# A change to a kernel

A Trainium2 kernel in Tile. Each change is traced through the code before it is run; then its result is given, and at the end why.

## The inputs

From the reference program:

~~~python
D_MODEL = 1024
BATCH = 1
SEQ = 1024
DEPTH = 2
N_MIXERS = 2
N_GLA = (DEPTH + 1) // 2
N_DIFF = DEPTH // 2
GLA_HEADS = 4
GLA_DK = D_MODEL // 2
GLA_DV = D_MODEL
GLA_HK = GLA_DK // GLA_HEADS
GLA_HV = GLA_DV // GLA_HEADS
GLA_GATE_RANK = 16
GLA_TAU = 16.0
GLA_CHUNK = 64
DIFF_HEADS = 8
DIFF_HEAD_DIM = D_MODEL // (2 * DIFF_HEADS)
Q_BLOCK = 128
D_FF = -(-8 * D_MODEL // (3 * 256)) * 256
NORM_EPS = 1e-6
SUBLN_EPS = 1e-5
kernel_name = "hybrid_gla_diffattn_swiglu"
_drawn_inputs = setup_inputs
def setup_inputs(seed: int = 0) -> dict:
    key = jax.random.key(seed)
    ks = jax.random.split(key, 20)
    D = D_MODEL
    def w(k, shape, fan_in):
        return jax.random.normal(k, shape, jnp.float32) * fan_in ** -0.5
    def gain(k, shape):
        return 1.0 + 0.02 * jax.random.normal(k, shape, jnp.float32)
    gla_in_w = 2 * GLA_DK + 2 * GLA_DV
    return {
        "x": jax.random.normal(ks[0], (BATCH, SEQ, D), jnp.float32),
        "gla_w_in": w(ks[1], (N_GLA, D, gla_in_w), D),
        "gla_w_gate_a": w(ks[2], (N_GLA, D, GLA_GATE_RANK), D),
        "gla_w_gate_b": w(ks[3], (N_GLA, GLA_GATE_RANK, GLA_DK), GLA_GATE_RANK),
        "gla_b_gate": 0.1 * jax.random.normal(ks[4], (N_GLA, GLA_DK), jnp.float32),
        "gla_norm": gain(ks[5], (N_GLA, GLA_HV)),
        "gla_w_out": w(ks[6], (N_GLA, GLA_DV, D), GLA_DV),
        "diff_w_in": w(ks[7], (N_DIFF, D, 3 * D), D),
        "diff_lam_q1": 0.1 * jax.random.normal(ks[8], (N_DIFF, DIFF_HEAD_DIM), jnp.float32),
        "diff_lam_k1": 0.1 * jax.random.normal(ks[9], (N_DIFF, DIFF_HEAD_DIM), jnp.float32),
        "diff_lam_q2": 0.1 * jax.random.normal(ks[10], (N_DIFF, DIFF_HEAD_DIM), jnp.float32),
        "diff_lam_k2": 0.1 * jax.random.normal(ks[11], (N_DIFF, DIFF_HEAD_DIM), jnp.float32),
        "diff_norm": gain(ks[12], (N_DIFF, 2 * DIFF_HEAD_DIM)),
        "diff_w_out": w(ks[13], (N_DIFF, D, D), D),
        "norm_mixer": gain(ks[14], (DEPTH, D)),
        "norm_ffn": gain(ks[15], (DEPTH, D)),
        "ffn_w_in": w(ks[16], (DEPTH, D, 2 * D_FF), D),
        "ffn_w_out": w(ks[17], (DEPTH, D_FF, D), D_FF),
        "norm_final": gain(ks[18], (D,)),
    }
def setup_inputs(seed=0):
    import zlib
    import numpy as np
    out = dict(_drawn_inputs(seed))
    spreads = {}
    factors = {'gla_norm': 3.797,
     'diff_lam_k1': 8.0,
     'diff_lam_q2': 8.0,
     'diff_norm': 6.419,
     'norm_ffn': 2.761,
     'norm_final': 2.902}
    for name, (base, spread) in spreads.items():
        noise = np.random.default_rng([zlib.crc32(name.encode()), seed]).standard_normal(out[name].shape)
        drawn = base * np.exp(spread * noise) if base else spread * noise
        out[name] = __import__('jax').numpy.asarray(drawn.astype(out[name].dtype))
    for name, factor in factors.items():
        out[name] = (out[name] * factor).astype(out[name].dtype)
    return out
~~~

## The kernel

This version passes the check below.

~~~python
import math
from contextlib import ExitStack
import concourse.bass as bass
import concourse.tile as tile
from concourse import mybir
from concourse._compat import with_exitstack
F32 = mybir.dt.float32
F32R = mybir.dt.float32r
BF16 = mybir.dt.bfloat16
U8 = mybir.dt.uint8
AF = mybir.ActivationFunctionType
ALU = mybir.AluOpType
AX = mybir.AxisListType
P = 128
S = 1024
D = 1024
KD = D // P
NH = 2
HT = S // NH
GH = 4
CPH = HT // P
DH = 8
DFT = 22
LEVELS = (64, 32, 16, 8, 4, 2, 1)
LAMBDA_INIT = 0.8 - 0.6 * math.exp(-0.3 * 1)
def merge(main, filler):
    if not main:
        return list(filler)
    out, done = [], 0
    n, k = len(main), len(filler)
    for i, f in enumerate(main):
        out.append(f)
        upto = (i + 1) * k // n
        out.extend(filler[done:upto])
        done = upto
    return out
def emit(steps):
    for f in steps:
        f()
@with_exitstack
def trunk_kernel(ctx: ExitStack, tc: tile.TileContext, xT, gin, gv, ga, gb, gout,
                 din, dv, dout, fin, fout, vecs, lamv, outT):
    nc = tc.nc
    mm = nc.tensor.matmul
    const = ctx.enter_context(tc.tile_pool(name="const", bufs=1))
    xpool = ctx.enter_context(tc.tile_pool(name="xpool", bufs=1))
    hpool = ctx.enter_context(tc.tile_pool(name="hpool", bufs=1))
    wpool = ctx.enter_context(tc.tile_pool(name="wpool", bufs=4))
    tmp = ctx.enter_context(tc.tile_pool(name="tmp", bufs=2))
    psA = ctx.enter_context(tc.tile_pool(name="psA", bufs=3, space=bass.MemoryType.PSUM))
    ident = const.tile([P, P], F32, name="ident")
    identb = const.tile([P, P], BF16, name="identb")
    ones = const.tile([P, P], F32, name="ones")
    cmask = const.tile([P, P], BF16, name="cmask")
    vec = const.tile([P, 48], F32, name="vec")
    neglam = const.tile([P, 1], F32, name="neglam")
    gdiff = const.tile([P, 1], F32, name="gdiff")
    eps6 = const.tile([P, 1], F32, name="eps6")
    eps5 = const.tile([P, 1], F32, name="eps5")
    xt = [[xpool.tile([P, HT], F32, name=f"x{k}_{s}") for s in range(NH)] for k in range(KD)]
    for s in range(NH):
        for k in range(KD):
            nc.sync.dma_start(out=xt[k][s], in_=xT[k * P:(k + 1) * P, s * HT:(s + 1) * HT])
    nc.scalar.dma_start(out=vec, in_=vecs)
    nc.vector.memset(ones, 1.0)
    nc.vector.memset(eps6, 1e-6)
    nc.vector.memset(eps5, 1e-5)
    nc.gpsimd.affine_select(out=ident, in_=ones, pattern=[[-1, P]], base=0, channel_multiplier=1,
                            compare_op=ALU.is_equal, fill=0.0)
    nc.vector.tensor_copy(out=identb, in_=ident)
    nc.vector.memset(cmask, 0.0)
    nc.gpsimd.affine_select(out=cmask, in_=cmask, pattern=[[-1, P]], base=0, channel_multiplier=1,
                            compare_op=ALU.is_ge, fill=-1e30)
    dots = const.tile([P, 2], F32, name="dots")
    def lam_consts():
        lamb = tmp.tile([P, HT], F32, name="sq", bufs=2)[:, :256].rearrange("p (a b) -> p a b", a=4)
        nc.scalar.dma_start(out=lamb, in_=lamv.partition_broadcast(P))
        pr = tmp.tile([P, HT], F32, name="sq", bufs=2)[:, :128].rearrange("p (a b) -> p a b", a=2)
        for i in range(2):
            nc.vector.tensor_tensor(out=pr[:, i, :], in0=lamb[:, 2 * i, :], in1=lamb[:, 2 * i + 1, :], op=ALU.mult)
        nc.vector.reduce_sum(out=dots, in_=pr, axis=AX.X)
        nc.scalar.activation(out=dots, in_=dots, func=AF.Exp)
        nc.vector.tensor_tensor(out=neglam, in0=dots[:, 1:2], in1=dots[:, 0:1], op=ALU.subtract)
        nc.vector.tensor_scalar(out=neglam, in0=neglam, scalar1=-LAMBDA_INIT, scalar2=None, op0=ALU.add)
        nc.vector.tensor_scalar(out=gdiff, in0=vec[:, 42:43], scalar1=1.0 - LAMBDA_INIT, scalar2=None,
                                op0=ALU.mult)
    def load_w(src, pool=None):
        raw = wpool.tile([P, 1024], F32, name="wraw", bufs=2)
        pool = pool or wpool
        hi = pool.tile([P, 1024], F32R, name="whi")
        lo = pool.tile([P, 1024], F32R, name="wlo")
        nc.sync.dma_start(out=raw, in_=src)
        nc.scalar.copy(out=hi, in_=raw)
        nc.vector.tensor_tensor(out=lo, in0=raw, in1=hi.bitcast(F32), op=ALU.subtract)
        return hi, lo
    def split(hi, lo, src):
        ins = nc.scalar.copy(out=hi, in_=src)
        nc.vector.tensor_tensor(out=lo, in0=src, in1=hi.bitcast(F32), op=ALU.subtract)
        return ins
    def mm3(ps, ahi, alo, bhi, blo, start, stop):
        mm(ps, ahi, bhi, start=start, stop=False)
        mm(ps, ahi, blo, start=False, stop=False)
        mm(ps, alo, bhi, start=False, stop=stop)
    def rstd_of(sqsum, n, eps, pspool, tag):
        ps = pspool.tile([P, HT], F32, name="ps_n", tag=tag)
        mm(ps, ones, sqsum, start=True, stop=True)
        rs = tmp.tile([P, HT], F32, name="rs", bufs=1)
        t = tmp.tile([P, HT], F32, name="sq", bufs=2)
        nc.scalar.activation(out=rs, in_=ps, func=AF.Ln, scale=1.0 / n, bias=eps6 if eps == 1e-6 else eps5)
        nc.scalar.activation(out=rs, in_=rs, func=AF.Exp, scale=-0.5)
        nc.vector.scalar_tensor_tensor(out=t, in0=ps, scalar=n * eps, in1=rs, op0=ALU.add, op1=ALU.mult)
        nc.vector.scalar_tensor_tensor(out=t, in0=t, scalar=-0.5 / n, in1=rs, op0=ALU.mult, op1=ALU.mult)
        nc.vector.scalar_tensor_tensor(out=rs, in0=t, scalar=1.5, in1=rs, op0=ALU.add, op1=ALU.mult)
        return rs
    def rms_stats(s):
        acc = tmp.tile([P, HT], F32, name="sqacc", bufs=1)
        for k in range(KD):
            if k == 0:
                nc.scalar.activation(out=acc, in_=xt[k][s], func=AF.Square)
            else:
                sq = tmp.tile([P, HT], F32, name="sq", bufs=2)
                nc.scalar.activation(out=sq, in_=xt[k][s], func=AF.Square)
                nc.vector.tensor_tensor(out=acc, in0=acc, in1=sq, op=ALU.add)
        return rstd_of(acc, D, 1e-6, psA, "psA")
    hh = [[None] * NH for _ in range(KD)]
    hl = [[None] * NH for _ in range(KD)]
    def norm_h(gcol, s):
        rs = rms_stats(s)
        for k in range(KD):
            t = tmp.tile([P, HT], F32, name="sq", bufs=2)
            nc.vector.scalar_tensor_tensor(out=t, in0=xt[k][s], scalar=vec[:, gcol + k:gcol + k + 1],
                                           in1=rs, op0=ALU.mult, op1=ALU.mult)
            hh[k][s] = hpool.tile([P, HT], F32R, name=f"hh{k}_{s}")
            hl[k][s] = hpool.tile([P, HT], F32R, name=f"hl{k}_{s}")
            split(hh[k][s], hl[k][s], t)
    def h_of(s):
        return [hh[k][s] for k in range(KD)], [hl[k][s] for k in range(KD)]
    def proj_half(w, s, ps):
        hi, lo = w
        for k in range(KD):
            mm3(ps, hi[:, k * P:(k + 1) * P], lo[:, k * P:(k + 1) * P], hh[k][s], hl[k][s],
                k == 0, k == KD - 1)
    def proj_group(items, s):
        for k in range(KD):
            for (hi, lo), ps in items:
                mm3(ps, hi[:, k * P:(k + 1) * P], lo[:, k * P:(k + 1) * P], hh[k][s], hl[k][s],
                    k == 0, k == KD - 1)
    def out_half(wts, acts, s, m, pool=None):
        ps = psA.tile([P, HT], F32, name="psA") if pool is None else pool.tile([P, HT], F32, name="psF")
        n = len(wts)
        for i, ((hi, lo), (ah, al)) in enumerate(zip(wts, acts)):
            mm3(ps, hi[:, m * P:(m + 1) * P], lo[:, m * P:(m + 1) * P], ah, al, i == 0, i == n - 1)
        nc.vector.tensor_tensor(out=xt[m][s], in0=xt[m][s], in1=ps, op=ALU.add)
    norm_h(0, 0)
    with ExitStack() as pc:
        gp = pc.enter_context(tc.tile_pool(name="gp", bufs=1))
        psB = pc.enter_context(tc.tile_pool(name="psB", bufs=5, space=bass.MemoryType.PSUM))
        spare = {"s": None, "i": 0}
        def work():
            if spare["s"] is None:
                return gp.tile([P, HT], F32, name="u", bufs=6)
            i = spare["i"] = (spare["i"] + 1) % 22
            if i >= 16:
                return gp.tile([P, HT], F32, name="u", bufs=6)
            return hpool.tile([P, HT], F32, name="u", tag=f"h{'hl'[i % 2]}{i // 2}_{spare['s']}")
        gbt = gp.tile([P, 512], F32, name="gbt")
        nc.scalar.dma_start(out=gbt, in_=gb)
        attn = [gp.tile([P, HT], F32, name=f"attn{i}") for i in range(2)]
        g1 = [gp.tile([P, HT], F32, name=f"g1_{s}") for s in range(NH)]
        umat = gp.tile([P, P], F32, name="umat")
        masks = {}
        tl = {}
        def gate1(s):
            w = load_w(ga)
            ps = psA.tile([P, HT], F32, name="psA")
            proj_half(w, s, ps)
            nc.vector.tensor_copy(out=g1[s], in_=ps)
            nc.vector.memset(g1[s][32:33, :], 1.0)
        def build_masks():
            nc.gpsimd.memset(umat, 1.0 / 16.0)
            nc.gpsimd.affine_select(out=umat, in_=umat, pattern=[[1, P]], base=0, channel_multiplier=-1,
                                    compare_op=ALU.is_ge, fill=0.0)
            for a in attn:
                nc.gpsimd.memset(a, 0.0)
            for m in LEVELS + (0,):
                n = 512 if m == 0 else 256
                mf = work()[:, :n]
                nc.gpsimd.memset(mf, 1.0)
                mk = gp.tile([P, n], U8, name=f"mask{m}")
                if m == 0:
                    nc.gpsimd.affine_select(out=mf, in_=mf, pattern=[[0, CPH], [-1, P]], base=0,
                                            channel_multiplier=1, compare_op=ALU.is_equal, fill=0.0)
                else:
                    nb = P // (2 * m)
                    nc.gpsimd.affine_select(out=mf, in_=mf, pattern=[[0, CPH], [-2 * m, nb], [0, m]], base=0,
                                            channel_multiplier=1, compare_op=ALU.is_ge, fill=0.0)
                    nc.gpsimd.affine_select(out=mf, in_=mf, pattern=[[0, CPH], [2 * m, nb], [0, m]],
                                            base=m - 1, channel_multiplier=-1, compare_op=ALU.is_ge, fill=0.0)
                nc.gpsimd.tensor_copy(out=mk, in_=mf)
                masks[m] = mk
        def qk_out(which, u, ps):
            t = gp.tile([P, HT], F32, name=which, bufs=2)
            if which == "q":
                nc.scalar.mul(t, ps, 128 ** -0.5)
            else:
                nc.scalar.copy(out=t, in_=ps)
            tl[which, u] = t
        def norm_late():
            with tc.issue_after(tl["done", GH - 2].ins):
                norm_h(0, 1)
        def qkv_steps(u):
            s, h = divmod(u, GH)
            steps = []
            def qk(which, idx):
                w = load_w(gin[idx])
                ps = psA.tile([P, HT], F32, name="psA")
                proj_half(w, s, ps)
                qk_out(which, u, ps)
            def vstep(t, c):
                if t == 0:
                    c["w"] = [load_w(gv[h, i]) for i in range(2)]
                if t % 2 == 0:
                    c["ps"] = psA.tile([P, HT], F32, name="psA")
                    tl["v", u, t // 2] = gp.tile([P, 2, 256], F32, name=f"v{t // 2}", bufs=2)
                ps = c["ps"][:, (t % 2) * 256:(t % 2 + 1) * 256]
                o = t * P
                for k in range(KD):
                    hi, lo = c["w"][k // 4]
                    j = (k % 4) * 256
                    mm3(ps, hh[k][s][:, o:o + P], hl[k][s][:, o:o + P], hi[:, j:j + 256], lo[:, j:j + 256],
                        k == 0, k == KD - 1)
                if t % 2 == 1:
                    nc.scalar.copy(out=tl["v", u, t // 2].rearrange("p a b -> p (a b)"), in_=c["ps"])
            cv = {}
            if u > 0:
                steps.append(lambda: qk("q", h))
                steps.append(lambda: qk("k", 4 + h))
            for t in range(CPH):
                steps.append(lambda t=t: vstep(t, cv))
            if u == GH:
                steps.insert(0, norm_late)
                steps.append(lambda: gate1(1))
            return steps
        def r_steps(u):
            s, h = divmod(u, GH)
            def rstep(vt):
                w = load_w(gin[8 + 2 * h + vt])
                ps = psA.tile([P, HT], F32, name="psA")
                proj_half(w, s, ps)
                t = gp.tile([P, HT], F32, name=f"sr{vt}")
                nc.scalar.copy(out=t, in_=ps)
                tl["r", u, vt] = t
            return [lambda vt=vt: rstep(vt) for vt in range(2)]
        def unit_steps(u):
            s, h = divmod(u, GH)
            c = {}
            steps = []
            at = attn[u % 2]
            def gate():
                zp = psB.tile([P, HT], F32, name="psB")
                for t in range(CPH):
                    mm(zp[:, t * P:(t + 1) * P], g1[s][:, t * P:(t + 1) * P], gbt[:, h * P:(h + 1) * P],
                       start=True, stop=True)
                e = work()
                nc.scalar.activation(out=e, in_=zp, func=AF.Abs)
                nc.scalar.activation(out=e, in_=e, func=AF.Exp, scale=-1.0)
                nc.scalar.activation(out=e, in_=e, func=AF.Ln, bias=1.0)
                gk = work()
                nc.vector.scalar_tensor_tensor(out=gk, in0=zp, scalar=0.0, in1=e, op0=ALU.min, op1=ALU.subtract)
                bp = psB.tile([P, HT], F32, name="psB")
                for t in range(CPH):
                    mm(bp[:, t * P:(t + 1) * P], gk[:, t * P:(t + 1) * P], umat, start=True, stop=True)
                c["b"] = work()
                nc.scalar.copy(out=c["b"], in_=bp)
            steps.append(gate)
            def level(m):
                q, k, b = tl["q", u], tl["k", u], c["b"]
                v4 = lambda t: t.rearrange("p (n two m) -> p n two m", two=2, m=m)
                bv, qv, kv, av = v4(b), v4(q), v4(k), v4(at)
                n = HT // (2 * m)
                mid = bv[:, :, 0, m - 1:m].broadcast_to([P, n, m])
                L = work()
                Lv = v4(L)
                ps = psB.tile([P, HT], F32, name="psB")
                nc.vector.tensor_tensor(out=Lv[:, :, 1, :], in0=bv[:, :, 1, :], in1=mid, op=ALU.subtract)
                if m > 1:
                    nc.vector.tensor_tensor(out=Lv[:, :, 0, :], in0=mid, in1=bv[:, :, 0, :], op=ALU.subtract)
                    nc.scalar.activation(out=L, in_=L, func=AF.Exp)
                    nc.vector.tensor_tensor(out=Lv[:, :, 0, :], in0=Lv[:, :, 0, :], in1=kv[:, :, 0, :], op=ALU.mult)
                    st = L
                else:
                    nc.scalar.activation(out=Lv[:, :, 1, :], in_=Lv[:, :, 1, :], func=AF.Exp)
                    st = k
                nc.vector.tensor_tensor(out=Lv[:, :, 1, :], in0=Lv[:, :, 1, :], in1=qv[:, :, 1, :], op=ALU.mult)
                nb = n // CPH
                for t in range(CPH):
                    mm(ps[:, t * 64:(t + 1) * 64].rearrange("p (n m) -> p n m", m=m),
                       st[:, t * P:(t + 1) * P], Lv[:, t * nb:(t + 1) * nb, 1, :], start=True, stop=True)
                w = lambda t: t.rearrange("p (n m) -> p n m", m=m)
                nc.vector.copy_predicated(out=av[:, :, 1, :], mask=w(masks[m]), data=w(ps[:, :256]))
            def diag():
                q, k = tl["q", u], tl["k", u]
                ps = psB.tile([P, HT], F32, name="psB")
                for t in range(CPH):
                    sl = slice(t * P, (t + 1) * P)
                    mm(ps[:, sl], k[:, sl], q[:, sl], start=True, stop=True)
                nc.vector.copy_predicated(out=at, mask=masks[0], data=ps)
            def kdec():
                k, b = tl["k", u], c["b"]
                c["n"] = CPH if s == 0 else CPH - 1
                kd = work()
                b3 = b.rearrange("p (c t) -> p c t", t=P)
                nc.vector.tensor_tensor(out=kd.rearrange("p (c t) -> p c t", t=P),
                                        in0=b3[:, :, P - 1:P].broadcast_to([P, CPH, P]), in1=b3, op=ALU.subtract)
                nc.scalar.activation(out=kd, in_=kd, func=AF.Exp)
                nc.vector.tensor_tensor(out=kd, in0=kd, in1=k, op=ALU.mult)
                tp = psB.tile([P, HT], F32, name="psB")
                for t in range(c["n"]):
                    nc.tensor.transpose(tp[:, t * P:(t + 1) * P], kd[:, t * P:(t + 1) * P], ident)
                c["kdT"] = work()
                nc.scalar.copy(out=c["kdT"][:, :c["n"] * P], in_=tp[:, :c["n"] * P])
            def qdec():
                eb = work()
                nc.scalar.activation(out=eb, in_=c["b"], func=AF.Exp)
                c["last"] = gp.tile([P, CPH], F32, name="last", bufs=2)
                nc.vector.tensor_copy(out=c["last"], in_=eb.rearrange("p (c t) -> p c t", t=P)[:, :, P - 1])
                nc.vector.tensor_tensor(out=eb, in0=eb, in1=tl["q", u], op=ALU.mult)
                c["qe"] = eb
            def state():
                kdT, last = c["kdT"], c["last"]
                for t in range(c["n"]):
                    if t % 2 == 0:
                        kv = psB.tile([P, HT], F32, name="psB")
                    cc = s * CPH + t
                    kvp = kv[:, (t % 2) * 256:(t % 2 + 1) * 256]
                    mm(kvp, kdT[:, t * P:(t + 1) * P], tl["v", u, t // 2][:, t % 2, :], start=True, stop=True)
                    if t == CPH - 1:
                        st = gp.tile([P, 256], F32, name=f"sth{h}")
                    else:
                        st = gp.tile([P, 256], F32, name="st", bufs=3)
                    if cc == 0:
                        nc.vector.tensor_copy(out=st, in_=kvp)
                    else:
                        nc.vector.scalar_tensor_tensor(out=st, in0=tl["s", h, cc], scalar=last[:, t:t + 1],
                                                       in1=kvp, op0=ALU.mult, op1=ALU.add)
                    tl["s", h, cc + 1] = st
            def outp(vt):
                ps = psB.tile([P, HT], F32, name="psB")
                vs = slice(vt * P, (vt + 1) * P)
                for t in range(CPH):
                    cc = s * CPH + t
                    sl = slice(t * P, (t + 1) * P)
                    mm(ps[:, sl], tl["v", u, t // 2][:, t % 2, vs], at[:, sl], start=True, stop=cc == 0)
                    if cc > 0:
                        mm(ps[:, sl], tl["s", h, cc][:, vs], c["qe"][:, sl], start=False, stop=True)
                o = work()
                nc.scalar.copy(out=o, in_=ps)
                c["o", vt] = o
            def norm():
                for vt in range(2):
                    nc.scalar.activation(out=tl["r", u, vt], in_=tl["r", u, vt], func=AF.Silu)
                nc.scalar.preload_act_table_set("natural_log_exp_and_others")
                acc = tmp.tile([P, HT], F32, name="sqacc", bufs=1)
                sq = tmp.tile([P, HT], F32, name="sq", bufs=2)
                nc.scalar.activation(out=acc, in_=c["o", 0], func=AF.Square)
                nc.scalar.activation(out=sq, in_=c["o", 1], func=AF.Square)
                nc.vector.tensor_tensor(out=acc, in0=acc, in1=sq, op=ALU.add)
                rs = rstd_of(acc, 256, 1e-6, psB, "psB")
                for vt in range(2):
                    o = c["o", vt]
                    nc.vector.scalar_tensor_tensor(out=o, in0=o, scalar=vec[:, 40 + vt:41 + vt],
                                                   in1=tl["r", u, vt], op0=ALU.mult, op1=ALU.mult)
                    nc.vector.tensor_tensor(out=o, in0=o, in1=rs, op=ALU.mult)
                    oh = gp.tile([P, HT], F32R, name=f"oh{vt}", bufs=1)
                    ol = gp.tile([P, HT], F32R, name=f"ol{vt}", bufs=1)
                    tl["done", u] = split(oh, ol, o)
                    tl["on", u, vt] = (oh, ol)
            steps.append(lambda: level(64))
            steps.append(kdec)
            steps.append(lambda: level(32))
            steps.append(qdec)
            steps.append(lambda: level(16))
            steps.append(state)
            for m in (8, 4, 2, 1):
                steps.append(lambda m=m: level(m))
            steps.append(diag)
            for vt in range(2):
                steps.append(lambda vt=vt: outp(vt))
            steps.append(norm)
            return steps
        def out_steps(u):
            s, h = divmod(u, GH)
            c = {}
            def one(m):
                if m == 0:
                    c["w"] = [load_w(gout[(2 * h + i) * P:(2 * h + i + 1) * P, :]) for i in range(2)]
                out_half(c["w"], [tl["on", u, vt] for vt in range(2)], s, m)
            return [lambda m=m: one(m) for m in range(KD)]
        w0 = [load_w(ga), load_w(gin[0]), load_w(gin[4])]
        pss = [psA.tile([P, HT], F32, name="psA") for _ in range(3)]
        proj_group(list(zip(w0, pss)), 0)
        nc.vector.tensor_copy(out=g1[0], in_=pss[0])
        nc.vector.memset(g1[0][32:33, :], 1.0)
        qk_out("q", 0, pss[1])
        qk_out("k", 0, pss[2])
        build_masks()
        lam_consts()
        emit(qkv_steps(0))
        NU = NH * GH
        for u in range(NU):
            fill = r_steps(u)
            if u > 0:
                fill += out_steps(u - 1)
            if u + 1 < NU:
                fill += qkv_steps(u + 1)
            spare["s"] = {0: 1, 1: 1, 2: 1, 4: 0, 5: 0, 6: 0}.get(u)
            emit(merge(unit_steps(u), fill))
            if u == NU - 2:
                with tc.issue_after(tl["done", u].ins):
                    norm_h(16, 0)
        emit(out_steps(NU - 1))
    def swiglu(layer, gcol, next_norm, first=0):
        with ExitStack() as pc:
            fp = pc.enter_context(tc.tile_pool(name=f"fp{layer}", bufs=2, reuse_waits="tile"))
            psF = pc.enter_context(tc.tile_pool(name=f"psF{layer}", bufs=5, space=bass.MemoryType.PSUM,
                                                reuse_waits="tile"))
            acts = {}
            wts = {}
            def load_in(f):
                wts[f] = (load_w(fin[layer, f]), load_w(fin[layer, DFT + f]))
            def inp(f, s):
                wg, wu = wts[f]
                pg = psA.tile([P, HT], F32, name="psA")
                proj_half(wg, s, pg)
                pu = psA.tile([P, HT], F32, name="psA")
                proj_half(wu, s, pu)
                sg = fp.tile([P, HT], F32, name="sg")
                nc.scalar.activation(out=sg, in_=pg, func=AF.Silu)
                nc.vector.tensor_tensor(out=sg, in0=sg, in1=pu, op=ALU.mult)
                ah = fp.tile([P, HT], F32R, name="ah", bufs=8)
                al = fp.tile([P, HT], F32R, name="al", bufs=8)
                split(ah, al, sg)
                acts[f, s] = (ah, al)
            def load_out(fs, pool):
                return [load_w(fout[layer, f * P:(f + 1) * P, :], pool) for f in fs]
            def outp(w, fs, s):
                for m in range(KD):
                    out_half(w, [acts[f, s] for f in fs], s, m, psF)
            load_in(0)
            load_in(1)
            inp(0, first)
            inp(1, first)
            norm_h(gcol, 1 - first)
            inp(0, 1 - first)
            inp(1, 1 - first)
            NC = DFT // 2
            for c in range(1, NC):
                for f in (2 * c, 2 * c + 1):
                    load_in(f)
                    inp(f, 0)
                    inp(f, 1)
                if c < NC - 1:
                    w = load_out((2 * c - 2, 2 * c - 1), fp)
                    outp(w, (2 * c - 2, 2 * c - 1), 0)
                    outp(w, (2 * c - 2, 2 * c - 1), 1)
            fa, fb = (2 * NC - 4, 2 * NC - 3), (2 * NC - 2, 2 * NC - 1)
            wa = load_out(fa, fp)
            wb = load_out(fb, None)
            outp(wa, fa, 0)
            outp(wb, fb, 0)
            next_norm()
            outp(wa, fa, 1)
            outp(wb, fb, 1)
    swiglu(0, 16, lambda: norm_h(8, 0))
    with ExitStack() as pc:
        ap = pc.enter_context(tc.tile_pool(name="ap", bufs=1, reuse_waits="tile"))
        psS = pc.enter_context(tc.tile_pool(name="psS", bufs=2, space=bass.MemoryType.PSUM, reuse_waits="tile"))
        psC = pc.enter_context(tc.tile_pool(name="psC", bufs=1, space=bass.MemoryType.PSUM, reuse_waits="tile"))
        ql = [[ap.tile([P, HT], F32R, name=f"ql{i}_{m}") for m in range(2)] for i in range(2)]
        for i in range(2):
            for m in range(2):
                nc.gpsimd.memset(ql[i][m][64:128, :].bitcast(F32), 0.0)
        tl = {}
        scale = 64 ** -0.5
        def dproj_steps(n):
            cq, ck, cv = {}, {}, {}
            def qstep(s):
                if "w" not in cq:
                    cq["w"] = load_w(din[n])
                ps = psA.tile([P, HT], F32, name="psA")
                proj_half(cq["w"], s, ps)
                for m in range(2):
                    src = ps[64 * m:64 * m + 64, :]
                    hi = ap.tile([P, HT], F32R, name=f"qh{m}", bufs=2)
                    nc.scalar.copy(out=hi[0:64, :], in_=src)
                    nc.scalar.copy(out=hi[64:128, :], in_=src)
                    nc.vector.tensor_tensor(out=ql[s][m][0:64, :], in0=src, in1=hi[0:64, :].bitcast(F32),
                                            op=ALU.subtract)
                    tl["q", n, s, m] = (hi, ql[s][m])
            def kstep(s):
                if "w" not in ck:
                    ck["w"] = load_w(din[DH + n])
                ps = psA.tile([P, HT], F32, name="psA")
                proj_half(ck["w"], s, ps)
                for m in range(2):
                    src = ps[64 * m:64 * m + 64, :]
                    kk = ap.tile([P, HT], F32R, name=f"kk{m}", bufs=3)
                    nc.scalar.copy(out=kk[0:64, :], in_=src)
                    nc.vector.tensor_tensor(out=kk[64:128, :], in0=src, in1=kk[0:64, :].bitcast(F32),
                                            op=ALU.subtract)
                    tl["k", n, s, m] = kk
            def vstep(t):
                if t == 0:
                    cv["w"] = [load_w(dv[n // 2, i]) for i in range(2)]
                    tl["v", n // 2] = ap.tile([P, 8, 256], F32, name="vd", bufs=1)
                if t % 2 == 0:
                    cv["ps"] = psA.tile([P, HT], F32, name="psA")
                ps = cv["ps"][:, (t % 2) * 256:(t % 2 + 1) * 256]
                s, o = t // CPH, (t % CPH) * P
                for k in range(KD):
                    hi, lo = cv["w"][k // 4]
                    j = (k % 4) * 256
                    mm3(ps, hh[k][s][:, o:o + P], hl[k][s][:, o:o + P], hi[:, j:j + 256], lo[:, j:j + 256],
                        k == 0, k == KD - 1)
                if t % 2 == 1:
                    nc.scalar.copy(out=tl["v", n // 2][:, t - 1:t + 1, :].rearrange("p a b -> p (a b)"),
                                   in_=cv["ps"])
            Q = [lambda s=s: qstep(s) for s in range(NH)]
            K = [lambda s=s: kstep(s) for s in range(NH)]
            V = [lambda t=t: vstep(t) for t in range(8)] if n % 2 == 0 else []
            return Q, K, V
        def att_steps(n, s):
            v = n % 2
            c = {}
            def scores(i):
                W = (i + 1) * P
                o = (i % CPH) * P
                sums = []
                for m in range(2):
                    qh, qlo = tl["q", n, s, m]
                    sp = psS.tile([P, S], F32, name="sp")
                    for b in range((W + HT - 1) // HT):
                        w = min(HT, W - b * HT)
                        kk = tl["k", n, b, m]
                        out = sp[:, b * HT:b * HT + w]
                        lastb = b * HT + w == W
                        mm(out, qh[:, o:o + P], kk[:, :w], start=True, stop=False)
                        mm(out, qlo[:, o:o + P], kk[:, :w], start=False, stop=not lastb)
                        if lastb:
                            mm(sp[:, W - P:W], identb, cmask, start=False, stop=True)
                    mx = ap.tile([P, 1], F32, name="mx", bufs=4)
                    nc.vector.reduce_max(out=mx, in_=sp[:, :W], axis=AX.X)
                    nc.vector.tensor_scalar(out=mx, in0=mx, scalar1=-scale, scalar2=None, op0=ALU.mult)
                    p = ap.tile([P, S], F32, name=f"p{m}", bufs=2 - m)
                    sm = ap.tile([P, 1], F32, name="sm", bufs=6)
                    nc.scalar.activation(out=p[:, :W], in_=sp[:, :W], func=AF.Exp, scale=scale, bias=mx,
                                         accum_out=sm)
                    nc.vector.reciprocal(out=sm, in_=sm)
                    if m == 1:
                        nc.vector.tensor_tensor(out=sm, in0=sm, in1=neglam, op=ALU.mult)
                    c["p", i, m] = p
                    sums.append(sm)
                p0, p1 = c["p", i, 0], c["p", i, 1]
                nc.vector.tensor_scalar(out=p0[:, :W], in0=p0[:, :W], scalar1=sums[0], scalar2=None, op0=ALU.mult)
                nc.vector.scalar_tensor_tensor(out=p0[:, :W], in0=p1[:, :W], scalar=sums[1], in1=p0[:, :W],
                                               op0=ALU.mult, op1=ALU.add)
            def values(i):
                o = (i % CPH) * P
                p0 = c["p", i, 0]
                aT = ap.tile([P, S], F32, name="aT", bufs=1)
                for b0 in range(0, i + 1, 4):
                    nb = min(4, i + 1 - b0)
                    tp = psC.tile([P, HT], F32, name="psC")
                    for j in range(nb):
                        nc.tensor.transpose(tp[:, j * P:(j + 1) * P], p0[:, (b0 + j) * P:(b0 + j + 1) * P], ident)
                    nc.scalar.copy(out=aT[:, b0 * P:(b0 + nb) * P], in_=tp[:, :nb * P])
                op = psC.tile([P, HT], F32, name="psC")
                for j in range(i + 1):
                    mm(op[:, :P], tl["v", n // 2][:, j, v * P:(v + 1) * P], aT[:, j * P:(j + 1) * P],
                       start=j == 0, stop=j == i)
                if o == 0:
                    c["o"] = tmp.tile([P, HT], F32, name="sqacc", bufs=1)
                nc.scalar.copy(out=c["o"][:, o:o + P], in_=op[:, :P])
            def dnorm():
                o = c["o"]
                sq = tmp.tile([P, HT], F32, name="sq", bufs=2)
                nc.scalar.activation(out=sq, in_=o, func=AF.Square)
                rs = rstd_of(sq, 128, 1e-5, psC, "psC")
                nc.vector.scalar_tensor_tensor(out=o, in0=o, scalar=gdiff, in1=rs, op0=ALU.mult, op1=ALU.mult)
                oh = ap.tile([P, HT], F32R, name="doh", bufs=2)
                ol = ap.tile([P, HT], F32R, name="dol", bufs=2)
                split(oh, ol, o)
                tl["on", n, s] = (oh, ol)
            i0 = s * CPH
            st = [lambda: scores(i0)]
            for i in range(i0, i0 + CPH):
                if i + 1 < i0 + CPH:
                    st.append(lambda i=i: scores(i + 1))
                st.append(lambda i=i: values(i))
            st.append(dnorm)
            return st
        def dout_steps(n, s):
            c = wout.setdefault(n, {})
            def one(m):
                if "w" not in c:
                    c["w"] = [load_w(dout[n * P:(n + 1) * P, :])]
                out_half(c["w"], [tl["on", n, s]], s, m)
            return [lambda m=m: one(m) for m in range(KD)]
        wout = {}
        nc.scalar.preload_act_table_set("natural_log_exp_and_others")
        proj = [dproj_steps(n) for n in range(DH)]
        Q, K, V = proj[0]
        emit([Q[0], K[0]] + V[:4])
        norm_h(8, 1)
        for n in range(DH - 1):
            Q, K, V = proj[n]
            dprev = dout_steps(n - 1, 1) if n > 0 else []
            if n > 0:
                emit(V[:4])
            emit(merge(att_steps(n, 0), [Q[1], K[1]] + merge(dprev, V[4:])))
            Q, K, V = proj[n + 1]
            emit(merge(att_steps(n, 1), [Q[0], K[0]] + dout_steps(n, 0)))
        n = DH - 1
        emit([K[1], Q[1]])
        emit(merge(att_steps(n, 1), dout_steps(n - 1, 1)))
        emit(dout_steps(n, 1))
        norm_h(24, 1)
        emit(att_steps(n, 0))
        emit(dout_steps(n, 0))
    def final(s):
        rs = rms_stats(s)
        for k in range(KD):
            nc.vector.scalar_tensor_tensor(out=xt[k][s], in0=xt[k][s], scalar=vec[:, 32 + k:33 + k], in1=rs,
                                           op0=ALU.mult, op1=ALU.mult)
            nc.sync.dma_start(out=outT[k * P:(k + 1) * P, s * HT:(s + 1) * HT], in_=xt[k][s])
    swiglu(1, 24, lambda: final(0), first=1)
    final(1)
def _layout(i):
    import numpy as np
    f = lambda a: np.ascontiguousarray(np.asarray(a))
    def mtiles(w):
        k, m = w.shape
        return f(w.reshape(k // P, P, m // P, P).transpose(2, 1, 0, 3).reshape(m // P, P, (k // P) * P))
    def vtiles(w):
        k, m = w.shape
        return f(w.reshape(2, 4, P, m // 256, 256).transpose(3, 0, 2, 1, 4).reshape(m // 256, 2, P, 1024))
    a = {n: np.asarray(v) for n, v in i.items()}
    gw, dw = a["gla_w_in"][0], a["diff_w_in"][0]
    out = {}
    out["xT"] = f(a["x"][0].T)
    out["gin"] = mtiles(np.concatenate([gw[:, :1024], gw[:, 2048:]], axis=1))
    out["gv"] = vtiles(gw[:, 1024:2048])
    out["ga"] = mtiles(np.pad(a["gla_w_gate_a"][0], ((0, 0), (0, 112))))[0]
    gb = np.zeros((P, 512), np.float32)
    gb[:16] = a["gla_w_gate_b"][0]
    gb[32] = a["gla_b_gate"][0]
    out["gb"] = gb
    out["gout"] = f(a["gla_w_out"][0])
    out["din"] = mtiles(dw[:, :2048])
    out["dv"] = vtiles(dw[:, 2048:])
    out["dout"] = f(a["diff_w_out"][0])
    out["fin"] = f(np.stack([mtiles(a["ffn_w_in"][l]) for l in range(2)]))
    out["fout"] = f(a["ffn_w_out"])
    col = lambda v: v.reshape(-1, P).T
    vecs = np.zeros((P, 48), np.float32)
    for j, v in enumerate((a["norm_mixer"][0], a["norm_mixer"][1], a["norm_ffn"][0], a["norm_ffn"][1],
                           a["norm_final"])):
        vecs[:, 8 * j:8 * j + 8] = col(v)
    vecs[:, 40:42] = col(a["gla_norm"][0])
    vecs[:, 42:43] = col(a["diff_norm"][0])
    out["vecs"] = vecs
    out["lamv"] = f(np.stack([a[n][0] for n in ("diff_lam_q1", "diff_lam_k1", "diff_lam_q2", "diff_lam_k2")]))
    return out
_ORDER = ["xT", "gin", "gv", "ga", "gb", "gout", "din", "dv", "dout", "fin", "fout", "vecs", "lamv"]
def kernel(**inputs):
    import numpy as np
    import concourse.bacc as _bacc
    import concourse.tile as _tile
    from concourse import mybir as _mybir
    from concourse.bass_utils import run_bass_kernel_spmd as _run
    nc = _bacc.Bacc("TRN2", target_bir_lowering=False, num_devices=1)
    lay = _layout(inputs)
    arrays, args = {}, []
    for name in _ORDER:
        a = lay[name]
        arrays[f"in_{name}"] = a
        args.append(nc.dram_tensor(f"in_{name}", a.shape, _mybir.dt.from_np(a.dtype), kind="ExternalInput").ap())
    args.append(nc.dram_tensor("out_0", (D, S), _mybir.dt.float32, kind="ExternalOutput").ap())
    with _tile.TileContext(nc) as tc:
        trunk_kernel(tc, *args)
    r = _run(nc, [arrays], core_ids=[0])
    return np.ascontiguousarray(r.results[0]["out_0"].T)[None]
~~~

## The check

Each version is built for the chip and then run in the instruction-level simulator with its race detector on. The run must end, and the outputs must be finite and agree with the reference within bounds. A version can fail by a data race, a semaphore race, a deadlock, NaN or inf, wrong values, a read of memory that it has not written, or a refusal by the build. The simulator fills memory that was never written with NaN and refuses most reads of bytes that still belong to an earlier tile. Tile gives a tile its slot at its first write; tiles of one tag take their slots in the order in which the code first writes them, while other ready work may be reordered; a deadlock over slots is found when the kernel is built.

## Change 1, to the kernel above

~~~diff
--- before.py
+++ after.py
@@ -47,7 +47,6 @@
     hpool = ctx.enter_context(tc.tile_pool(name="hpool", bufs=1))
     wpool = ctx.enter_context(tc.tile_pool(name="wpool", bufs=4))
     tmp = ctx.enter_context(tc.tile_pool(name="tmp", bufs=2))
-    psA = ctx.enter_context(tc.tile_pool(name="psA", bufs=3, space=bass.MemoryType.PSUM))
     ident = const.tile([P, P], F32, name="ident")
     identb = const.tile([P, P], BF16, name="identb")
     ones = const.tile([P, P], F32, name="ones")
@@ -101,6 +100,9 @@
         mm(ps, ahi, bhi, start=start, stop=False)
         mm(ps, ahi, blo, start=False, stop=False)
         mm(ps, alo, bhi, start=False, stop=stop)
+    gemm_ps = {}
+    def exp_ln_table():
+        return tc.keep_in_program_order(nc.scalar.preload_act_table_set("natural_log_exp_and_others"))
     def rstd_of(sqsum, n, eps, pspool, tag):
         ps = pspool.tile([P, HT], F32, name="ps_n", tag=tag)
         mm(ps, ones, sqsum, start=True, stop=True)
@@ -121,7 +123,7 @@
                 sq = tmp.tile([P, HT], F32, name="sq", bufs=2)
                 nc.scalar.activation(out=sq, in_=xt[k][s], func=AF.Square)
                 nc.vector.tensor_tensor(out=acc, in0=acc, in1=sq, op=ALU.add)
-        return rstd_of(acc, D, 1e-6, psA, "psA")
+        return rstd_of(acc, D, 1e-6, gemm_ps["pool"], "psA")
     hh = [[None] * NH for _ in range(KD)]
     hl = [[None] * NH for _ in range(KD)]
     def norm_h(gcol, s):
@@ -146,22 +148,26 @@
                 mm3(ps, hi[:, k * P:(k + 1) * P], lo[:, k * P:(k + 1) * P], hh[k][s], hl[k][s],
                     k == 0, k == KD - 1)
     def out_half(wts, acts, s, m, pool=None):
-        ps = psA.tile([P, HT], F32, name="psA") if pool is None else pool.tile([P, HT], F32, name="psF")
+        pool = pool or gemm_ps["pool"]
+        ps = pool.tile([P, HT], F32, name="psA")
         n = len(wts)
         for i, ((hi, lo), (ah, al)) in enumerate(zip(wts, acts)):
             mm3(ps, hi[:, m * P:(m + 1) * P], lo[:, m * P:(m + 1) * P], ah, al, i == 0, i == n - 1)
         nc.vector.tensor_tensor(out=xt[m][s], in0=xt[m][s], in1=ps, op=ALU.add)
-    norm_h(0, 0)
     with ExitStack() as pc:
         gp = pc.enter_context(tc.tile_pool(name="gp", bufs=1))
+        psA = pc.enter_context(tc.tile_pool(name="psA", bufs=3, space=bass.MemoryType.PSUM))
         psB = pc.enter_context(tc.tile_pool(name="psB", bufs=5, space=bass.MemoryType.PSUM))
+        gemm_ps["pool"] = psA
+        with tc.issue_after(nc.scalar.preload_act_table_set("natural_log_exp_and_others").ins):
+            norm_h(0, 0)
         spare = {"s": None, "i": 0}
         def work():
             if spare["s"] is None:
-                return gp.tile([P, HT], F32, name="u", bufs=6)
+                return gp.tile([P, HT], F32, name="u", bufs=5)
             i = spare["i"] = (spare["i"] + 1) % 22
             if i >= 16:
-                return gp.tile([P, HT], F32, name="u", bufs=6)
+                return gp.tile([P, HT], F32, name="u", bufs=5)
             return hpool.tile([P, HT], F32, name="u", tag=f"h{'hl'[i % 2]}{i // 2}_{spare['s']}")
         gbt = gp.tile([P, 512], F32, name="gbt")
         nc.scalar.dma_start(out=gbt, in_=gb)
@@ -270,11 +276,11 @@
                 bp = psB.tile([P, HT], F32, name="psB")
                 for t in range(CPH):
                     mm(bp[:, t * P:(t + 1) * P], gk[:, t * P:(t + 1) * P], umat, start=True, stop=True)
-                c["b"] = work()
-                nc.scalar.copy(out=c["b"], in_=bp)
-            steps.append(gate)
+                tl["b", u] = gp.tile([P, HT], F32, name="b", bufs=2)
+                nc.scalar.copy(out=tl["b", u], in_=bp)
+            tl["gate", u] = gate
             def level(m):
-                q, k, b = tl["q", u], tl["k", u], c["b"]
+                q, k, b = tl["q", u], tl["k", u], tl["b", u]
                 v4 = lambda t: t.rearrange("p (n two m) -> p n two m", two=2, m=m)
                 bv, qv, kv, av = v4(b), v4(q), v4(k), v4(at)
                 n = HT // (2 * m)
@@ -306,7 +312,7 @@
                     mm(ps[:, sl], k[:, sl], q[:, sl], start=True, stop=True)
                 nc.vector.copy_predicated(out=at, mask=masks[0], data=ps)
             def kdec():
-                k, b = tl["k", u], c["b"]
+                k, b = tl["k", u], tl["b", u]
                 c["n"] = CPH if s == 0 else CPH - 1
                 kd = work()
                 b3 = b.rearrange("p (c t) -> p c t", t=P)
@@ -321,7 +327,7 @@
                 nc.scalar.copy(out=c["kdT"][:, :c["n"] * P], in_=tp[:, :c["n"] * P])
             def qdec():
                 eb = work()
-                nc.scalar.activation(out=eb, in_=c["b"], func=AF.Exp)
+                nc.scalar.activation(out=eb, in_=tl["b", u], func=AF.Exp)
                 c["last"] = gp.tile([P, CPH], F32, name="last", bufs=2)
                 nc.vector.tensor_copy(out=c["last"], in_=eb.rearrange("p (c t) -> p c t", t=P)[:, :, P - 1])
                 nc.vector.tensor_tensor(out=eb, in0=eb, in1=tl["q", u], op=ALU.mult)
@@ -359,7 +365,9 @@
             def norm():
                 for vt in range(2):
                     nc.scalar.activation(out=tl["r", u, vt], in_=tl["r", u, vt], func=AF.Silu)
-                nc.scalar.preload_act_table_set("natural_log_exp_and_others")
+                with tc.issue_after(exp_ln_table().ins):
+                    norm2()
+            def norm2():
                 acc = tmp.tile([P, HT], F32, name="sqacc", bufs=1)
                 sq = tmp.tile([P, HT], F32, name="sq", bufs=2)
                 nc.scalar.activation(out=acc, in_=c["o", 0], func=AF.Square)
@@ -407,6 +415,8 @@
         lam_consts()
         emit(qkv_steps(0))
         NU = NH * GH
+        units = [unit_steps(0)]
+        tl["gate", 0]()
         for u in range(NU):
             fill = r_steps(u)
             if u > 0:
@@ -414,16 +424,23 @@
             if u + 1 < NU:
                 fill += qkv_steps(u + 1)
             spare["s"] = {0: 1, 1: 1, 2: 1, 4: 0, 5: 0, 6: 0}.get(u)
-            emit(merge(unit_steps(u), fill))
+            st = units[u]
+            if u + 1 < NU:
+                units.append(unit_steps(u + 1))
+                st = st[:7] + [tl["gate", u + 1]] + st[7:]
+            emit(merge(st, fill))
             if u == NU - 2:
                 with tc.issue_after(tl["done", u].ins):
                     norm_h(16, 0)
         emit(out_steps(NU - 1))
-    def swiglu(layer, gcol, next_norm, first=0):
+    def swiglu(layer, gcol, next_norm, first=0, post=None):
         with ExitStack() as pc:
             fp = pc.enter_context(tc.tile_pool(name=f"fp{layer}", bufs=2, reuse_waits="tile"))
             psF = pc.enter_context(tc.tile_pool(name=f"psF{layer}", bufs=5, space=bass.MemoryType.PSUM,
                                                 reuse_waits="tile"))
+            psA = pc.enter_context(tc.tile_pool(name=f"psA{layer}", bufs=3, space=bass.MemoryType.PSUM,
+                                                reuse_waits="tile"))
+            gemm_ps["pool"] = psA
             acts = {}
             wts = {}
             def load_in(f):
@@ -463,19 +480,25 @@
                     w = load_out((2 * c - 2, 2 * c - 1), fp)
                     outp(w, (2 * c - 2, 2 * c - 1), 0)
                     outp(w, (2 * c - 2, 2 * c - 1), 1)
+            pre = exp_ln_table()
             fa, fb = (2 * NC - 4, 2 * NC - 3), (2 * NC - 2, 2 * NC - 1)
             wa = load_out(fa, fp)
             wb = load_out(fb, None)
             outp(wa, fa, 0)
             outp(wb, fb, 0)
-            next_norm()
+            with tc.issue_after(pre.ins):
+                next_norm()
             outp(wa, fa, 1)
             outp(wb, fb, 1)
+            if post is not None:
+                post()
     swiglu(0, 16, lambda: norm_h(8, 0))
     with ExitStack() as pc:
         ap = pc.enter_context(tc.tile_pool(name="ap", bufs=1, reuse_waits="tile"))
         psS = pc.enter_context(tc.tile_pool(name="psS", bufs=2, space=bass.MemoryType.PSUM, reuse_waits="tile"))
         psC = pc.enter_context(tc.tile_pool(name="psC", bufs=1, space=bass.MemoryType.PSUM, reuse_waits="tile"))
+        psA = pc.enter_context(tc.tile_pool(name="psD", bufs=2, space=bass.MemoryType.PSUM, reuse_waits="tile"))
+        gemm_ps["pool"] = psA
         ql = [[ap.tile([P, HT], F32R, name=f"ql{i}_{m}") for m in range(2)] for i in range(2)]
         for i in range(2):
             for m in range(2):
@@ -574,15 +597,14 @@
                     for j in range(nb):
                         nc.tensor.transpose(tp[:, j * P:(j + 1) * P], p0[:, (b0 + j) * P:(b0 + j + 1) * P], ident)
                     nc.scalar.copy(out=aT[:, b0 * P:(b0 + nb) * P], in_=tp[:, :nb * P])
-                op = psC.tile([P, HT], F32, name="psC")
+                if o == 0:
+                    c["op"] = psC.tile([P, HT], F32, name="psO")
                 for j in range(i + 1):
-                    mm(op[:, :P], tl["v", n // 2][:, j, v * P:(v + 1) * P], aT[:, j * P:(j + 1) * P],
+                    mm(c["op"][:, o:o + P], tl["v", n // 2][:, j, v * P:(v + 1) * P], aT[:, j * P:(j + 1) * P],
                        start=j == 0, stop=j == i)
-                if o == 0:
-                    c["o"] = tmp.tile([P, HT], F32, name="sqacc", bufs=1)
-                nc.scalar.copy(out=c["o"][:, o:o + P], in_=op[:, :P])
             def dnorm():
-                o = c["o"]
+                o = tmp.tile([P, HT], F32, name="sqacc", bufs=1)
+                nc.scalar.copy(out=o, in_=c["op"])
                 sq = tmp.tile([P, HT], F32, name="sq", bufs=2)
                 nc.scalar.activation(out=sq, in_=o, func=AF.Square)
                 rs = rstd_of(sq, 128, 1e-5, psC, "psC")
@@ -607,7 +629,6 @@
                 out_half(c["w"], [tl["on", n, s]], s, m)
             return [lambda m=m: one(m) for m in range(KD)]
         wout = {}
-        nc.scalar.preload_act_table_set("natural_log_exp_and_others")
         proj = [dproj_steps(n) for n in range(DH)]
         Q, K, V = proj[0]
         emit([Q[0], K[0]] + V[:4])
@@ -615,9 +636,11 @@
         for n in range(DH - 1):
             Q, K, V = proj[n]
             dprev = dout_steps(n - 1, 1) if n > 0 else []
-            if n > 0:
-                emit(V[:4])
-            emit(merge(att_steps(n, 0), [Q[1], K[1]] + merge(dprev, V[4:])))
+            if n > 0 and V:
+                emit([Q[1], K[1]] + V[:4])
+                emit(merge(att_steps(n, 0), merge(dprev, V[4:])))
+            else:
+                emit(merge(att_steps(n, 0), [Q[1], K[1]] + merge(dprev, V[4:])))
             Q, K, V = proj[n + 1]
             emit(merge(att_steps(n, 1), [Q[0], K[0]] + dout_steps(n, 0)))
         n = DH - 1
@@ -633,8 +656,7 @@
             nc.vector.scalar_tensor_tensor(out=xt[k][s], in0=xt[k][s], scalar=vec[:, 32 + k:33 + k], in1=rs,
                                            op0=ALU.mult, op1=ALU.mult)
             nc.sync.dma_start(out=outT[k * P:(k + 1) * P, s * HT:(s + 1) * HT], in_=xt[k][s])
-    swiglu(1, 24, lambda: final(0), first=1)
-    final(1)
+    swiglu(1, 24, lambda: final(0), first=1, post=lambda: final(1))
 def _layout(i):
     import numpy as np
     f = lambda a: np.ascontiguousarray(np.asarray(a))
~~~

### Trace

1. Hunks in order.
 - The global `psA` pool goes.
 - `gemm_ps` and `exp_ln_table` are added.
 - `rms_stats` and `out_half` take their PSUM pool from `gemm_ps["pool"]`; `out_half` names its tile "psA" in whichever pool it gets.
 - `psA` (3 banks) is opened in the GLA block, where `norm_h(0, 0)` moves.
 - Tag "u" goes from 6 slots to 5, and `b` becomes its own tag with `bufs=2`, kept under `tl["b", u]`.
 - `gate` leaves `steps` and is stored as `tl["gate", u]`.
 - `norm` is split into `norm` and `norm2`.
 - The unit loop runs `tl["gate", 0]()` first and puts gate u+1 at index 7 of unit u's steps.
 - `swiglu` gets its own `psA{layer}`, a table preload `pre`, and `post`.
 - Attention gets `psD` (2 banks) and tag "psO"; `values` writes four column blocks of one bank, and `dnorm` copies them once.
 - For even n above 0, Q[1] and K[1] move before V[:4].
 - `final(1)` moves into `post`.

2. PSUM banks. GLA: 3 + 5 = 8. SwiGLU: psF 5 + psA{layer} 3 = 8. Attention: `sp` is [P, 1024] F32, 4 KiB, so two banks in two slots make 4; tags "psC" and "psO" one each; `psD` 2. The total is 8, which is the bank count the Trainium skill's PSUM page gives.

3. SBUF in the GLA block, bytes per partition.
 - const 1888, with small tiles padded to 32; xpool 32768; hpool 65536; wpool 8192 + 16384 + 16384 = 40960; tmp 8192. Sum 149344.
 - gp: u 10240, b 4096, gbt 2048, attn 4096, g1 4096, umat 512, masks 7·256 + 512 = 2304, q and k 8192, v 8192, sr 4096, last 64, sth 4096, st 3072, oh/ol 8192. Sum 63296.
 - The total is 212640. The skill's SBUF page puts the usable size at about 208 KiB, 212992. It fits, by a thin margin.

4. Slots of "u". Can five slots lock? Tiles held over several steps are `kdT` (kdec to state), `qe` (qdec to outp) and the two `o` tiles (outp to norm). `b` no longer takes a slot. The gate's `e` and `gk` are consumed inside the gate. At most three tiles stay held while transient ones pass through, so this closes. In the spare mode a unit makes 14 `work()` calls against a cycle of 22 and no tile is held that long.

5. Names and pools. Is `gemm_ps["pool"]` set before its first use? It is assigned before the moved `norm_h(0, 0)`, again in each `swiglu`, and again before attention's projections. `post` runs inside the `with`, while `psA1` is open. These close.

6. Bank psO. Each `values(i)` starts its group with `start=j == 0`, which clears the bits of the whole bank. Are earlier columns harmed? Data stays, and group i is finished before group i+1: the next group needs `aT`, `bufs=1`, which waits for the reads of group i. Only bits of complete groups are lost. `dnorm` reads the bank after all four.

7. Two psD slots. One can be held by `cv["ps"]` between an even and an odd `vstep`; out_half tiles pass through the other and are freed by their `xt` add. For weights, the old order had cq, ck, the dout pair and two cv pairs outstanding; the new order uses Q[1] and K[1] before loading cv, so it asks for less. Closed.

8. The moved gate. What does gate u+1 read, and who wrote it? Its first matmul reads `g1[s][:, t * P:(t + 1) * P]` with `s, h = divmod(u, GH)`, and `gbt`, loaded at the start of the block.
 - Gate 0: `nc.vector.tensor_copy(out=g1[0], in_=pss[0])` and the memset of row 32 precede it.
 - Gates 1 to 3, during units 0 to 2: s = 0, the same `g1[0]`. Good.
 - Gate 4, during unit 3: s = 1, so `g1[1]`.

9. Who writes `g1[1]`? Only `gate1(1)`: `tensor_copy(out=g1[s], in_=ps)` and the memset of row 32. It is queued by `if u == GH:` ... `steps.append(lambda: gate1(1))`, the last entry of `qkv_steps(4)`, which is part of unit 3's fill. The diff leaves those lines alone.

10. The merge for u = 3, counted. Unit steps: level 64, kdec, level 32, qdec, level 16, state, levels 8, 4, 2, 1, diag, two outp, norm: 14, plus the gate makes n = 15. Fill: r_steps 2, out_steps(2) 8, qkv_steps(4) with norm_late, q, k, four v steps and gate1: 8, so k = 18. After main index i, `(i + 1) * k // n` fillers are out. Gate 4 is main index 7, preceded by 7·18//15 = 8 fillers. `gate1(1)` is filler 17, released after main index 14, since 14·18//15 = 16 and 15·18//15 = 18. The gate is therefore emitted seven main steps before the only writer of `g1[1]`.

11. Could something order the write first? Tile's dependencies follow the traced order: a read traced before the write becomes a write-after-read, so `gate1(1)` would follow the read. The old order had gate 4 as the first step of unit 4, after all of unit 3's fill, so the write came first. Also, `norm_late`, filler 10, comes after gate 4, so even its input `hh[k][1]` is not yet made.

12. Gates 5 to 7 read `g1[1]` after `gate1(1)` and are sound. Gate 4 alone is bad, in every schedule: its zp matmuls take 512 columns of a tile with no earlier write.

13. Forecast. Spaces, banks and slots hold. The certain fault is the read of unwritten `g1[1]` by `tl["gate", 4]`. The tile gets its slot only at a first write that comes later, so the bytes are either uninitialised NaN or not yet the tile's own; that should be reported as a read of unwritten memory. A build stop over the slot is the lesser possibility, and NaN spreading is a consequence of the same read.

Verdict before the run: it reads memory that it has not written, or goes out of bounds (chance of passing: 4 in 100).

### Result

The version read memory that it had not written, or went out of bounds.

~~~text
RuntimeError: Attempt to read data for sbuf tensor g1_1_217 (id: 70) accessed memory that's uninitialized
~~~

## Trying a fix

Steps 8 to 11 found it. The message's `g1_1_217` is likely `g1[1]`, named `g1_1` in the code, with 217 and id 70 assigned by the build. The read is gate 4 at main index 7, ahead of filler 17, `gate1(1)`.

~~~diff
--- before.py
+++ after.py
@@ -428,6 +428,9 @@
             if u + 1 < NU:
                 units.append(unit_steps(u + 1))
-                st = st[:7] + [tl["gate", u + 1]] + st[7:]
+                if u + 1 != GH:
+                    st = st[:7] + [tl["gate", u + 1]] + st[7:]
             emit(merge(st, fill))
+            if u + 1 == GH:
+                tl["gate", GH]()
             if u == NU - 2:
                 with tc.issue_after(tl["done", u].ins):
~~~

Gate 4 now follows all 18 fillers, so both writes of `g1[1]` precede its read; the other gates keep their early place. Unit 3's merge returns to 14 main steps. Gate 4 takes two transient "u" slots after unit 3's tiles have had their last use, and no tile is added. The remaining risk is a fault in the later attention or SwiGLU hunks that the early stop hid; their banks and write orders count out. Chance of passing: 87 in 100.

The patched version passed the check.

The run confirms the cause and passes with the other gate moves kept; the patched version was not run on a chip. The patch cures the fault: gate 4 now reads data already written. It gives up the early place of that one gate. Another place to mend is `qkv_steps(4)`: with `gate1(1)` right behind `norm_late`, gate 4 could, by the count, stand at main index 10; that was not run.

## Why change 1 failed

The deciding rule is the check's own: a matmul's read of a tile must follow a write of the bytes it reads. Tile keeps the traced order of a read and a write of the same bytes and cannot move a later write ahead of an earlier read. Before the change, gate 4 was the first step of unit 4, after all of unit 3's fill, and that position alone protected it.

On a chip (not run) the code has unit 4's gates computed from leftover bytes, so the result would be harmed.

The trace in hindsight. The forecast was right, by the real cause. Steps 9 and 10 decided it: they found the sole writer and counted its place in `merge`. Those counts recompute, as do the 212640 bytes, the three eight-bank totals and the 14 `work()` calls. The result settles the doubt in step 13: the build did not stop over the slot, and the message names the unwritten read, not NaN. The failing run does not by itself settle the values and order beyond the point of failure; the patched version, which keeps the other hunks, passed as a whole.

To carry over. When a step is moved earlier, above all across an interleaving helper such as `merge`, count where the writer of each tile it reads lands in the new order, especially for the one trip where an index such as `s` changes.
